# A change to a kernel

A Trainium2 kernel in raw Bass. Each change is traced through the code before it is run; then its result is given, and at the end why.

## The inputs

From the reference program:

~~~python
D_MODEL = 1024
BATCH = 1
SEQ = 512
DEPTH = 1
HEAD_DIM = 64
SWA_Q_HEADS = 8
SWA_KV_HEADS = 2
SWA_WINDOW = 128
FOX_HEADS = 8
BLOCK = 128
ROPE_THETA = 10000.0
N_EXPERTS = 32
TOP_K = 4
D_FF_EXPERT = D_MODEL
SWIGLU_LIMIT = 7.0
SWIGLU_ALPHA = 1.702
EPS = 1e-6
NEG = -1e30
ATTN_SCALE = HEAD_DIM ** -0.5
SWA_Q_W = SWA_Q_HEADS * HEAD_DIM
SWA_KV_W = SWA_KV_HEADS * HEAD_DIM
FOX_W = FOX_HEADS * HEAD_DIM
IN_SPLITS = (SWA_Q_W, SWA_KV_W, SWA_KV_W, FOX_W, FOX_W, FOX_W, FOX_HEADS, 2 * D_MODEL)
IN_W = SWA_Q_W + 2 * SWA_KV_W + 3 * FOX_W + FOX_HEADS + 2 * D_MODEL
kernel_name = "hybrid_swa_sink_fox_moe_block"
_drawn_inputs = setup_inputs
def setup_inputs(seed: int = 0) -> dict:
    key = jax.random.key(seed)
    ks = jax.random.split(key, 24)
    f32 = jnp.float32
    def nrm(k, shape, scale):
        return jax.random.normal(k, shape, f32) * scale
    L = DEPTH
    return {
        "x": nrm(ks[0], (BATCH, SEQ, D_MODEL), 1.0),
        "positions": (jnp.arange(SEQ, dtype=jnp.int32)[None, :]
                      + jax.random.randint(ks[1], (BATCH, 1), 0, 4096, dtype=jnp.int32)),
        "norm1_g": 1.0 + nrm(ks[2], (L, D_MODEL), 0.02),
        "w_in": nrm(ks[3], (L, D_MODEL, IN_W), D_MODEL ** -0.5),
        "b_forget": 3.0 + nrm(ks[4], (L, FOX_HEADS), 0.5),
        "b_gate": nrm(ks[5], (L, 2 * D_MODEL), 0.02),
        "q_norm_swa": 1.0 + nrm(ks[6], (L, HEAD_DIM), 0.02),
        "k_norm_swa": 1.0 + nrm(ks[7], (L, HEAD_DIM), 0.02),
        "sinks": nrm(ks[8], (L, SWA_Q_HEADS), 0.5),
        "q_norm_fox": 1.0 + nrm(ks[9], (L, HEAD_DIM), 0.02),
        "k_norm_fox": 1.0 + nrm(ks[10], (L, HEAD_DIM), 0.02),
        "w_o_swa": nrm(ks[11], (L, SWA_Q_W, D_MODEL), SWA_Q_W ** -0.5),
        "w_o_fox": nrm(ks[12], (L, FOX_W, D_MODEL), FOX_W ** -0.5),
        "w_out": nrm(ks[13], (L, D_MODEL, D_MODEL), D_MODEL ** -0.5),
        "norm2_g": 1.0 + nrm(ks[14], (L, D_MODEL), 0.02),
        "w_router": nrm(ks[15], (L, D_MODEL, N_EXPERTS), D_MODEL ** -0.5),
        "b_router": nrm(ks[16], (L, N_EXPERTS), 0.01),
        "w_gate_up": nrm(ks[17], (L, N_EXPERTS, D_MODEL, 2 * D_FF_EXPERT), D_MODEL ** -0.5),
        "b_gate_up": nrm(ks[18], (L, N_EXPERTS, 2 * D_FF_EXPERT), 0.01),
        "w_down": nrm(ks[19], (L, N_EXPERTS, D_FF_EXPERT, D_MODEL), D_FF_EXPERT ** -0.5),
        "b_down": nrm(ks[20], (L, N_EXPERTS, D_MODEL), 0.01),
    }
def setup_inputs(seed=0):
    import zlib
    import numpy as np
    out = dict(_drawn_inputs(seed))
    spreads = {}
    factors = {'b_gate': 4.408,
     'q_norm_swa': 3.457,
     'k_norm_swa': 3.969,
     'sinks': 31.057,
     'k_norm_fox': 3.563,
     'b_gate_up': 8.0,
     'b_down': 8.0}
    for name, (base, spread) in spreads.items():
        noise = np.random.default_rng([zlib.crc32(name.encode()), seed]).standard_normal(out[name].shape)
        drawn = base * np.exp(spread * noise) if base else spread * noise
        out[name] = __import__('jax').numpy.asarray(drawn.astype(out[name].dtype))
    for name, factor in factors.items():
        out[name] = (out[name] * factor).astype(out[name].dtype)
    return out
~~~

## The kernel

This version passes the check below. Parts that the changes do not touch are left out, as marked.

~~~python
from contextlib import ExitStack
import numpy as np
import concourse.bass as bass
from concourse import mybir
F32 = mybir.dt.float32
F32R = mybir.dt.float32r
BF16 = mybir.dt.bfloat16
I32 = mybir.dt.int32
ALU = mybir.AluOpType
ACT = mybir.ActivationFunctionType
AX = mybir.AxisListType
P = 128
# ... lines 13 to 21 left out
GROUP = 32
N_GROUPS = 3
SLOTS = GROUP * N_GROUPS
# ... lines 25 to 29 left out
def bc(ap, axis, n):
    new = ap.unsqueeze(axis)
    shape = list(new.shape)
    shape[axis] = n
    return new.broadcast_to(shape)
def hybrid_block(nc, x, positions, norm1_g, w_in, b_forget, b_gate, q_norm_swa, k_norm_swa, sinks,
# ... lines 36 to 38 left out
    NB, KD = T // P, D // P
# ... lines 40 to 45 left out
    E, F = w_gate_up.shape[1], w_down.shape[2]
# ... lines 47 to 60 left out
    MAX_EXTRA = T * TOP_K // SMALL - 1
    LEVELS = -(-T // SMALL) - 1
    ITEMS = 2 * E + 2
    PAIRS = E // 2 - 1
    MAX_PAIRS = PAIRS + -(-MAX_EXTRA // 2)
# ... lines 66 to 70 left out
    with ExitStack() as ctx:
# ... lines 72 to 82 left out
            def put(self, name, shape, dt=F32):
                size = int(np.prod(shape[1:])) * (2 if dt == BF16 else 4)
                t = nc.alloc_sbuf_tensor_at(name, shape, dt, offset=self.at)
                Region.offset[name] = self.at
                self.at += (size + 31) // 32 * 32
                assert self.at <= self.end, (name, self.at - self.end)
                return t
        def in_place_of(old, name, shape, dt=F32):
            return nc.alloc_sbuf_tensor_at(name, shape, dt, offset=Region.offset[old])
        K = 1024
        stage, hold = Region(48 * K), Region(48 * K)
        xreg, r1, r2, work, const = Region(16 * K), Region(32 * K), Region(36 * K), Region(10 * K), Region(17 * K)
# ... lines 95 to 123 left out
        hT_h = r1.put("hT_h", [P, KD, T], F32R)
        hT_l = r1.put("hT_l", [P, KD, T], F32R)
        r1.rewind()
        oT_h = r1.put("oT_h", [P, KD, T], F32R)
        oT_l = r1.put("oT_l", [P, KD, T], F32R)
        r1.rewind()
        h2T = r1.put("h2T", [P, KD, T])
        h2n = r1.put("h2n", [P, NB, D])
# ... lines 132 to 136 left out
        xg = r2.put("xg", [SLOTS, D])
        xT = r2.put("xT", [P, KD, SLOTS])
        aT = r2.put("aT", [P, KD, SLOTS])
# ... lines 140 to 161 left out
        r_sb = in_place_of("lgT", "r_sb", [P, 4 * P])
        HN = SWA_H + FOX_H
        ident = const.put("ident", [P, P])
        ident_b = const.put("ident_b", [P, P], BF16)
# ... lines 166 to 175 left out
        first_place = const.put("first_place", [P, ITEMS])
        low_place = const.put("low_place", [P, ITEMS])
        end_place = const.put("end_place", [P, ITEMS])
# ... lines 179 to 188 left out
        g2_near = const.put("g2_near", [P, KD])
# ... lines 190 to 205 left out
        w_rt = const.put("w_rt", [P, KD, E])
# ... lines 207 to 217 left out
        b_dn = [in_place_of("upto", "b_dn0", [P, D // 2]), in_place_of("c_rows", "b_dn1", [P, D // 2])]
        gateT = in_place_of("hs_sum", "gateT", [P, P])
        lg = in_place_of("mask_b", "lg", [P, NB, E])
        r_gt = in_place_of("iota_i", "r_gt", [P, NB, E])
        r_eq = in_place_of("g_sw", "r_eq", [P, NB, E])
        r_in = in_place_of("mx", "r_in", [P, NB, E])
        r_ex = in_place_of("den", "r_ex", [P, NB, E])
        put_even, put_even_b = in_place_of("upto", "put_even", [P, T], F32R), in_place_of("c_rows", "put_even_b", [P, T], F32R)
        put_odd = in_place_of("w_rt", "put_odd", [P, T], F32R)
        token_of = in_place_of("lgT", "token_of", [P, T])
# ... lines 228 to 230 left out
        experts = r2.put("experts", [1, ITEMS], I32)
        pairs = r2.put("pairs", [1, 1], I32)
        idx_g = r2.put("idx_g", [SLOTS, 1], I32)
        row_f = r2.put("row_f", [P, 2])
        put_row = r2.put("put_row", [P, 3])
        row_all = r2.put("row_all", [P, ITEMS, 2])
# ... lines 237 to 267 left out
        sel_f = r2.put("sel_f", [P, NB, SLOTS])
# ... lines 269 to 272 left out
        r1.rewind()
        dn_odd0 = r1.put("dn_odd0", [P, 4 * D])
        act_gu = r1.put("act_gu", [P, 2 * KD, SLOTS])
        act_g, act_u = act_gu[:, 0:KD, :], act_gu[:, KD:, :]
        act_s = r1.put("act_s", [P, KD, SLOTS])
        put_last = in_place_of("act_s", "put_last", [P, T], F32R)
        y_last_hi = in_place_of("act_gu", "y_last_hi", [P, D // 2], F32R)
        y_last_lo = nc.alloc_sbuf_tensor_at("y_last_lo", [P, D // 2], F32R, offset=Region.offset["act_gu"] + 2 * K)
# ... lines 281 to 287 stand in the diff
        SUM_BANKS = slice(6, 8)
        LAST_BANKS = ((6, 2, 0, 5), (7, 3, 1, 4))
        LAST_BLOCKS = tuple((c, h) for h in (0, 1) for c in range(NB - 1)) + ((NB - 1, 0), (NB - 1, 1))
        BIAS_BANKS = (4, 5, 6, 7)
        xT_a = ps[:, 6, 0:5 * SLOTS].rearrange("p (k s) -> p k s", k=5)
        xT_b = ps[:, 7, 0:3 * SLOTS].rearrange("p (k s) -> p k s", k=3)
        list_v = ps[:, 3, 0:10].rearrange("p (a n) -> p a n", a=2)
# ... lines 295 to 304 left out
        def sem(name):
            return ctx.enter_context(nc.semaphore(name))
# ... lines 307 to 347 left out
        row_sum, gates_step = sem("row_sum"), sem("gates_step")
        sel_ready, list_ps, idx_ready, xg_in = sem("sel_ready"), sem("list_ps"), sem("idx_ready"), sem("xg_in")
        xT_ps, xT_ready = sem("xT_ps"), sem("xT_ready")
        gu_used = [sem(f"gu_used{q}") for q in range(KD // 2)]
        bank_done, gu_out, gu_biased = sem("bank_done"), sem("gu_out"), sem("gu_biased")
        g_ready, u_ready, sig_ready, gs_ready = sem("g_ready"), sem("u_ready"), sem("sig_ready"), sem("gs_ready")
        a_ready = sem("a_ready")
        dn_used = [sem(f"dn_used{j}") for j in (0, 1)]
        y_high, y_kept, put_ready = sem("y_high"), sem("y_kept"), sem("put_ready")
        last_down_done, last_high, last_kept = sem("last_down_done"), sem("last_high"), sem("last_kept")
        sums_ps, sums_added, out_done = sem("sums_ps"), sem("sums_added"), sem("out_done")
# ... lines 359 to 364 stand in the diff
            return 3 * i - i // 2
        def lists_before(i):
            return 2 * i - i // 2
        def counted(per_pair, at, pair):
            return at if pair is None else pair * per_pair + at
        def gu_chunk(k):
# ... lines 371 to 375 left out
        def rows_of(i):
            return xT_odd[:, :, :] if i % 2 else xT[:, :, 0:groups(i) * GROUP]
# ... lines 378 to 386 left out
        def turned(s, j):
            bank = ps[:, QKT_BANK[QKT.index((s, j)) % 4], :].rearrange("p (c n) -> p c n", c=NB)
# ... lines 389 to 418 left out
        def _(sp):
            for c in range(NB):
                sp.dma_start(x_tok[:, c, :], x_v[:, c, :]).then_inc(x_in[c], 16)
            sp.dma_start(bgu_rows[:, :], b_gate_up[0]).then_inc(bgu_in, 16)
            for g in range(G_END):
                if g >= 2:
                    sp.wait_ge(split_lo, g - 1)
                dst, s = st_w[:, g % 2], stage_in[g % 2]
                if g < 2 * N_WIDE:
                    c0 = g // 2 * 2 * GW
                    sp.dma_start(st_w_wide[g % 2], w_in_v[:, g % 2 * KH:(g % 2 + 1) * KH, c0:c0 + 2 * GW]).then_inc(s, 16)
                elif g < G_O:
                    c0 = g * GW if g < G_GATE else GATE + (g - G_GATE) * GW
                    sp.dma_start(dst, w_in_v[:, :, c0:c0 + GW]).then_inc(s, 16)
                elif g < G_OUT:
                    c0 = (g - G_O) * GW
                    sp.dma_start(dst[:, 0:4], w_oa_v[:, :, c0:c0 + GW]).then_inc(s, 16)
                    sp.dma_start(dst[:, 4:8], w_ob_v[:, :, c0:c0 + GW]).then_inc(s, 16)
                else:
                    c0 = (g - G_OUT) * GW
                    sp.dma_start(dst, w_out_v[:, :, c0:c0 + GW]).then_inc(s, 16)
                if g == 1:
                    sp.dma_start(wfl[:, :, 0:HF], w_in_v[:, :, FL:FL + HF]).then_inc(wfl_in, 16)
                    sp.dma_start(bf_bc[:, :], b_forget[0].partition_broadcast(P)).then_inc(small_in, 16)
                    sp.dma_start(sink_bc[:, :], sinks[0].partition_broadcast(P)).then_inc(small_in, 16)
                    sp.dma_start(brt[:, :], b_router[0].partition_broadcast(P)).then_inc(small_in, 16)
                    sp.dma_start(g_sw[:, 0, :], q_norm_swa[0].partition_broadcast(P)).then_inc(small_in, 16)
                    sp.dma_start(g_sw[:, 1, :], k_norm_swa[0].partition_broadcast(P)).then_inc(small_in, 16)
                    sp.dma_start(w_rt[:, :, :], w_router[0].rearrange("(k p) e -> p k e", p=P)).then_inc(small_in, 16)
                    with nc.allow_non_contiguous_dma(reason="a few hundred words onto partitions"):
                        sp.dma_start(pos_i[:, :], positions[0].rearrange("(c p) -> p c", p=P)).then_inc(small_in, 16)
                        for a, w in enumerate((q_norm_fox, k_norm_fox)):
                            for half in (0, 1):
                                sp.dma_start(g_fx[half * HD:(half + 1) * HD, a:a + 1],
                                             w[0].rearrange("(d o) -> d o", o=1)).then_inc(small_in, 16)
                        sp.dma_start(g2_near[:, :].rearrange("p (q a) -> p q a", a=2),
                                     norm2_g[0].rearrange("(q p a) -> p q a", p=P, a=2)).then_inc(small_in, 16)
            def load_gu(e, q):
                src = w_gu_v[e, q] if isinstance(e, int) else w_gu_v[bass.ds(e, 1), q].rearrange("a p n -> (a p) n")
                two = gu_head[:, 2 * q:2 * q + 2, :] if q < 3 else gu_tail[:, :, :]
                sp.dma_start(two.rearrange("p a n -> p (a n)"), src).then_inc(gu_in[q], 16)
            def load_dn(e, i, j):
                src = w_dn_v[e, j] if isinstance(e, int) else w_dn_v[bass.ds(e, 1), j].rearrange("a p n -> (a p) n")
                sp.dma_start(dn_chunk(i, j), src).then_inc(dn_in[i % 2][j], 16)
            sp.wait_ge(m_sum, KD)
            for q in range(3):
                load_gu(0, q)
            for c in range(NB):
                for h in (0, 1):
                    sp.dma_start(b_dn[h][c * E:(c + 1) * E, :], b_down[0][:, h * 512:(h + 1) * 512]).then_inc(b_dn_in, 16)
            sp.wait_ge(split_lo, G_END)
            load_gu(0, 3)
            sp.wait_ge(group_done, G_END)
            for j in (0, 1):
                load_dn(0, 0, j)
            for c in range(NB):
                sp.wait_ge(h2_ready, c + 1)
                sp.dma_start(h2_dram[c * P:(c + 1) * P, :], h2n[:, c, :]).then_inc(h2_stored, 16)
            sp.wait_ge(order_ready, 1)
            e1 = sp.value_load(experts[0:1, 1:2], min_val=0, max_val=E - 1)
            for j in (0, 1):
                load_dn(e1, 1, j)
            def gu_free(q, i, pair=None):
                if q < KD // 2 - 1:
                    sp.wait_ge(gu_used[q], counted(2, i, pair))
                else:
                    sp.wait_ge(bank_done, counted(5, groups_before(i), pair))
# ... lines 486 to 502 stand in the diff
                sp.dma_start(out[0, c * P:(c + 1) * P, cols], x_tok[:, c, cols]).then_inc(out_done, 16)
            sp.wait_ge(out_done, 2 * 16 * NB)
        @block.gpsimd
        def _(pool):
            steps = [0]
            def then(ins):
# ... lines 509 to 515 left out
            g.tensor_copy(ident_b[:, :], ident[:, :]).then_inc(ident_done, 1)
# ... lines 517 to 547 left out
            g.memset(limits[:, 0:E:2], float(T - SLOTS))
# ... lines 549 to 561 left out
            for u in range(BLOCKS):
# ... lines 563 to 565 left out
                g.tensor_copy(rden_wide[:, u % 2], bc(rden[:, 8 * u:8 * u + 8], 2, HD)).then_inc(den_ready, 1)
# ... lines 567 to 575 left out
            def gather(i):
                n = 2 * GROUP if i % 2 else SLOTS
                g.indirect_dma_start(out=xg[0:n, :], out_offset=None, in_=h2_dram[:, :],
                                     in_offset=bass.IndirectOffsetOnAxis(ap=idx_g[0:n, 0:1], axis=0)).then_inc(xg_in, 16)
            def put(table, n):
                g.tensor_scalar(table[:, :], token_of[:, :], put_row[:, n:n + 1], None, ALU.is_equal).then_inc(put_ready, 1)
# ... lines 582 to 585 left out
            pool.wait_ge(x_raw, 2)
            gather(2)
            pool.wait_ge(items_ready, 1)
            n_pairs = pool.value_load(pairs[0:1, 0:1], min_val=PAIRS, max_val=MAX_PAIRS)
# ... lines 590 to 596 left out
            with pool.Fori(0, n_pairs) as pair:
                pool.wait_ge(idx_ready, pair * 2 + 4)
                pool.wait_ge(x_raw, pair * 2 + 3)
# ... lines 600 to 602 left out
                g.tensor_copy(put_row[:, 0:1], row_all[:, bass.ds(pair * 2 + 1, 1), 0:1].rearrange("p a n -> p (a n)"))
                g.tensor_copy(put_row[:, 1:3], row_all[:, bass.ds(pair * 2 + 2, 1), :].rearrange("p a n -> p (a n)")).then_inc(row_copied, 1)
# ... lines 605 to 610 left out
                pool.wait_ge(x_raw, pair * 2 + 4)
                pool.sem_inc(turn, 1)
                gather(2)
            pool.wait_ge(a_ready, n_pairs * 2 + 2)
            pool.wait_ge(put_ready, n_pairs * 3 + 3)
            g.tensor_copy(put_row[:, 0:1], row_all[:, bass.ds(n_pairs * 2 + 1, 1), 0:1].rearrange("p a n -> p (a n)")).then_inc(row_copied, 1)
            pool.wait_ge(row_copied, n_pairs + 1)
# ... lines 618 to 620 left out
        def _(act):
# ... lines 622 to 761 left out
            def sigmoid(i, pair=None):
                s = slice(0, groups(i) * GROUP)
                act.wait_ge(g_ready, counted(2, i + 1, pair))
                if i > 0:
                    act.wait_ge(gs_ready, counted(2, i, pair))
                sc.activation(act_s[:, :, s], act_g[:, :, s], ACT.Sigmoid, scale=ALPHA).then_inc(sig_ready, 1)
            def weigh(i, pair=None):
                col = slice(i, i + 1) if pair is None else bass.ds(pair * 2 + i, 1)
                act.wait_ge(dn_used[1], counted(2, i + 1, pair))
                for a in (0,) if i % 2 else (0, 1):
                    ins = sc.activation(y_hi[i % 2 * 2 + a][:, :], ps[:, 5 - a, :], ACT.Identity,
                                        scale=gate_all[:, col, a:a + 1].rearrange("p a n -> p (a n)"))
# ... lines 774 to 776 left out
            n_pairs = act.value_load(pairs[0:1, 0:1], min_val=PAIRS, max_val=MAX_PAIRS)
            act.wait_ge(put_ready, 1)
            with act.Fori(0, n_pairs) as pair:
# ... lines 780 to 782 left out
            weigh(0, n_pairs)
            sigmoid(1, n_pairs)
            for h in (0, 1):
                act.wait_ge(last_down_done, h + 1)
                sc.activation(y_last[h][0][:, :], ps[:, 5 - h, :], ACT.Identity,
                              scale=gate_all[:, bass.ds(n_pairs * 2 + 1, 1), 0:1].rearrange("p a n -> p (a n)")).then_inc(last_high, 1)
        @block.vector
        def _(dve):
# ... lines 791 to 843 left out
            then(v.tensor_tensor(ang[:, :, :], bc(pos_f[:, :], 2, HD // 2), bc(inv[:, :], 1, NB), ALU.mult))
# ... lines 845 to 857 left out
            then(v.tensor_tensor(fl[:, :, :], ps[:, 6, 0:NB * HF].rearrange("p (c h) -> p c h", c=NB),
                                 bc(bf_bc[:, :], 1, NB), ALU.add))
# ... lines 860 to 863 left out
            for g in range(G_GATE, G_O):
# ... lines 865 to 872 left out
                if c == 1:
# ... lines 874 to 877 left out
                    for a in (0, 1):
                        g1, g2 = bc(g_sw[:, a, 0:H2], 1, NB), bc(g_sw[:, a, H2:HD], 1, NB)
# ... lines 880 to 884 left out
                if 2 <= c < NB + 2:
                    c -= 2
                    dve.wait_ge(hs_rstd, c + 1)
                    v.tensor_tensor(heads_f[c], heads_f[c], bc(hs_r[:, c, SWA_H:HN], 2, HD), ALU.mult)
                    then(v.tensor_tensor(heads_a[c], heads_a[c], bc(hs_r[:, c, 0:SWA_H], 2, HD), ALU.mult))
                    for a, h0, h1 in ((0, 0, HQ), (1, HQ, SWA_H)):
                        n = h1 - h0
                        v.tensor_tensor(rot[:, 0, h0:h1, :], heads_a[c][:, h0:h1, :], bc(rope_c[:, a, c, :], 1, n), ALU.mult)
                        v.tensor_tensor(rot[:, 1, h0:h1, 0:H2], heads_a[c][:, h0:h1, H2:HD],
                                        bc(rope_s[:, a, c, 0:H2], 1, n), ALU.mult)
                        then(v.tensor_tensor(rot[:, 1, h0:h1, H2:HD], heads_a[c][:, h0:h1, 0:H2],
                                             bc(rope_s[:, a, c, H2:HD], 1, n), ALU.mult))
# ... lines 897 to 1009 left out
            v.tensor_scalar(row_tab[:, :, :, 0], bc(zeros[:, :], 1, NB), tok_f[:, 0:1], None, ALU.add)
# ... lines 1011 to 1023 left out
            least = bc(top8[:, :, TOP_K - 1], 2, E)
            v.tensor_tensor(r_ex[:, :, :], lg[:, :, :], bc(top8[:, :, 0], 2, E), ALU.subtract).then_inc(r_shifted, 1)
# ... lines 1026 to 1032 left out
            then(v.tensor_tensor(r_in[:, :, :], r_in[:, :, :], bc(need[:, :], 2, E), ALU.is_le))
# ... lines 1034 to 1046 left out
            def item(i, pair):
                return slice(i, i + 1) if pair is None else bass.ds(pair * 2 + i, 1)
# ... lines 1049 to 1054 left out
            def pick(i, e, pair=None):
                dve.wait_ge(list_ps, counted(2, i, pair))
                v.tensor_copy(row_now[:, :, :], row_tab[:, :, bass.ds(e, 1), :].rearrange("p c a t -> p c (a t)"))
                choose(i, bass.ds(e, 1), pair)
            def keep_gates(i, pair=None):
                n = 1 if i % 2 else 2
                own_gates = gate_all[:, item(i, pair), 0:n].rearrange("p a n -> p (a n)")
                then_gates(v.tensor_reduce(own_gates, list_v[:, 0:n, 2:5], AX.X, ALU.add), i, 1, pair)
                then_gates(v.scalar_tensor_tensor(out=own_gates, in0=place_of[:, 0:n], scalar=low_place[:, item(i, pair)],
                                                  in1=own_gates, op0=ALU.is_ge, op1=ALU.mult), i, 2, pair)
                v.scalar_tensor_tensor(out=own_gates, in0=place_of[:, 0:n], scalar=end_place[:, item(i, pair)],
                                       in1=own_gates, op0=ALU.is_lt, op1=ALU.mult)
            def then_gates(ins, i, step, pair):
                ins.then_inc(gates_step, 1)
                dve.wait_ge(gates_step, counted(4, 2 * i + step, pair))
            def index(i, pair=None):
                n = 1 if i % 2 else 2
                dve.wait_ge(list_ps, counted(2, i + 1, pair))
                if i > 1:
                    dve.wait_ge(xg_in, counted(32, 16 * i - 16, pair))
                v.tensor_reduce(row_f[:, 0:n], list_v[:, 0:n, 0:2], AX.X, ALU.add).then_inc(row_sum, 1)
                dve.wait_ge(row_sum, counted(2, i + 1, pair))
                v.tensor_copy(idx_g[0:2 * GROUP, :], row_f[0:2 * GROUP, 0:1])
                if i % 2 == 0:
# ... lines 1079 to 1086 stand in the diff
                dve.wait_ge(xg_in, counted(32, 16 * i, pair))
                if i > 1:
                    dve.wait_ge(bank_done, counted(5, groups_before(i - 1), pair))
                near = xg[:, :].rearrange("s (k p a) -> s p k a", p=P, a=2)
                for n in range(groups(i)):
                    s = slice(n * GROUP, (n + 1) * GROUP)
                    for q in range(4):
                        r = slice(q * GROUP, (q + 1) * GROUP)
                        ins = v.transpose(turned_rows[r, :, s].rearrange("r (k a) s -> r k a s", a=2),
                                          near[s, r].rearrange("s p k a -> s k a p"))
                ins.then_inc(x_raw, 1)
                dve.wait_ge(x_raw, counted(2, i + 1, pair))
                v.tensor_tensor(turned_rows, turned_rows, bc(g2_near[:, :], 2, groups(i) * GROUP), ALU.mult).then_inc(xT_ready, 1)
            def turn_out(i, pair=None):
                if i > 0:
                    dve.wait_ge(a_ready, counted(2, i, pair))
                for n in range(groups(i)):
                    dve.wait_ge(bank_done, counted(5, groups_before(i) + n + 1, pair))
                    ins = v.transpose(act_gu[:, :, n * GROUP:(n + 1) * GROUP].rearrange("p (b k) s -> p b k s", k=4),
                                      ps[:, n, :].rearrange("p (b r k) -> p b k r", b=4, k=4))
                ins.then_inc(gu_out, 1)
            def activate(i, e, pair=None):
                at = bgu[:, e, :] if isinstance(e, int) else bgu[:, bass.ds(e, 1), :].rearrange("p a j -> p (a j)")
                rows = slice(0, groups(i) * GROUP)
                dve.wait_ge(gu_out, counted(2, i + 1, pair))
                v.tensor_tensor(act_gu[:, :, rows], act_gu[:, :, rows], bc(at, 2, groups(i) * GROUP), ALU.add).then_inc(gu_biased, 1)
                dve.wait_ge(gu_biased, counted(2, i + 1, pair))
                v.tensor_scalar(act_g[:, :, rows], act_g[:, :, rows], LIMIT, None, ALU.min).then_inc(g_ready, 1)
                v.tensor_scalar(act_u[:, :, rows], act_u[:, :, rows], LIMIT, -LIMIT, ALU.min, ALU.max).then_inc(u_ready, 1)
                dve.wait_ge(sig_ready, counted(2, i + 1, pair))
                v.tensor_tensor(act_g[:, :, rows], act_g[:, :, rows], act_s[:, :, rows], ALU.mult).then_inc(gs_ready, 1)
                dve.wait_ge(gs_ready, counted(2, i + 1, pair))
                dve.wait_ge(u_ready, counted(2, i + 1, pair))
                if i > 0:
                    dve.wait_ge(dn_used[1], counted(2, i, pair))
                v.scalar_tensor_tensor(out=aT[:, :, rows], in0=act_u[:, :, rows], scalar=1.0, in1=act_g[:, :, rows],
                                       op0=ALU.add, op1=ALU.mult).then_inc(a_ready, 1)
            def keep_low(i, pair=None):
                col = slice(i, i + 1) if pair is None else bass.ds(pair * 2 + i, 1)
                dve.wait_ge(y_high, counted(2, i + 1, pair))
                for a in (0,) if i % 2 else (0, 1):
                    n = i % 2 * 2 + a
                    ins = v.scalar_tensor_tensor(out=y_lo[n][:, :], in0=ps[:, 5 - a, :],
                                                 scalar=gate_all[:, col, a:a + 1].rearrange("p a n -> p (a n)"),
# ... lines 1131 to 1136 left out
            def add_bias(h):
                for c in range(NB):
                    dve.wait_ge(bdn_ps, h * NB + c + 1)
                    v.tensor_tensor(x_tok[:, c, h * 512:(h + 1) * 512], x_tok[:, c, h * 512:(h + 1) * 512],
                                    ps[:, BIAS_BANKS[c], :], ALU.add).then_inc(bdn_out, 1)
# ... lines 1142 to 1154 left out
            v.tensor_tensor(r_gt[:, :, :], r_ex[:, :, :], bc(zsum[:, :], 2, E), ALU.mult).then_inc(gates_ready, 1)
            index(0)
            dve.wait_ge(gates_ready, 1)
            then(v.tensor_copy(row_tab[:, :, :, 2], r_gt[:, :, :]))
            then(v.tensor_tensor(r_ex[:, :, :], r_gt[:, :, :], row_tab[:, :, :, 2], ALU.subtract))
            then(v.tensor_copy(row_tab[:, :, :, 3], r_ex[:, :, :]))
            v.tensor_tensor(row_tab[:, :, :, 4], r_ex[:, :, :], row_tab[:, :, :, 3], ALU.subtract).then_inc(rows0_ready, 1)
# ... lines 1162 to 1174 stand in the diff
            then(v.tensor_reduce(ext[:, :], over[:, :, :], AX.X, ALU.add))
            then(v.tensor_tensor_scan(ext_in[:, :], ext[:, :], zeros[:, :], 0.0, ALU.add, ALU.add))
            then(v.tensor_tensor(ext_ex[:, :], ext_in[:, :], ext[:, :], ALU.subtract))
            then(v.tensor_scalar(ext_ex[:, :], ext_ex[:, :], float(SMALL), None, ALU.mult))
            v.scalar_tensor_tensor(out=ext_ex[:, :], in0=big_row[:, :], scalar=-1.0 * GROUP, in1=ext_ex[:, :],
                                   op0=ALU.mult, op1=ALU.add)
# ... lines 1181 to 1185 left out
            then(v.tensor_reduce(x_low[:, :], from_own[:, :], AX.X, ALU.add))
            then(v.scalar_tensor_tensor(out=x_low[:, :], in0=number, scalar=float(SMALL), in1=x_low[:, :],
                                        op0=ALU.mult, op1=ALU.subtract))
            then(v.tensor_scalar(x_low[:, :], x_low[:, :], float(SMALL), None, ALU.add))
            then(v.tensor_tensor(x_first[:, :], x_low[:, :], x_limit[:, :], ALU.min))
            v.tensor_tensor(x_low[:, :], x_low[:, :], x_first[:, :], ALU.subtract)
# ... lines 1192 to 1200 stand in the diff
            v.tensor_copy(first_place[:, E:2 * E], extra_ps[:, 1, :])
            v.tensor_copy(low_place[:, E:2 * E], extra_ps[:, 2, :])
            v.tensor_scalar(end_place[:, E:2 * E], extra_ps[:, 2, :], float(SMALL), None, ALU.add)
            then(v.tensor_scalar(past[:, :], iota_f[0:1, 0:E:2], ext_in[0:1, E - 1:E], None, ALU.is_lt))
# ... lines 1205 to 1222 stand in the diff
                    later = dve.value_load(experts[0:1, bass.ds(pair * 2 + (i + 2), 1)], min_val=0, max_val=E - 1)
                    pick(i + 2, later, pair)
                    if i == 2:
                        for c in range(NB):
                            add_sums(c, pair * 4 + (c + 1))
                    turn_out(i, pair)
                    turn_rows(i + 1, pair)
                    index(i + 2, pair)
                    keep_gates(i + 2, pair)
                    activate(i, e, pair)
                    keep_low(i - 1, pair)
            keep_low(0, n_pairs)
            e = dve.value_load(experts[0:1, bass.ds(n_pairs * 2 + 1, 1)], min_val=0, max_val=E - 1)
            turn_out(1, n_pairs)
            activate(1, e, n_pairs)
            def keep_last_low(h):
                dve.wait_ge(last_high, h + 1)
                v.scalar_tensor_tensor(out=y_last[h][1][:, :], in0=ps[:, 5 - h, :],
                                       scalar=gate_all[:, bass.ds(n_pairs * 2 + 1, 1), 0:1].rearrange("p a n -> p (a n)"),
                                       in1=y_last[h][0][:, :].bitcast(F32), op0=ALU.mult, op1=ALU.subtract).then_inc(last_kept, 1)
            def add_last(n, c, h):
                cols = slice(h * 512, (h + 1) * 512)
                dve.wait_ge(sums_ps, n_pairs * 4 + (n + 1))
# ... lines 1246 to 1248 left out
            dve.wait_ge(sums_added, n_pairs * 4 + 1)
# ... lines 1250 to 1252 left out
        def _(pe):
# ... lines 1254 to 1307 left out
            def first_half(x, w, k, first=False):
                for c in range(NB):
                    ins = pe.matmul(ps[:, NB + c, :], x[:, k, c * P:(c + 1) * P], w[0][:, k], start=first, stop=False)
# ... lines 1311 to 1354 left out
            with pe.Fori(0, N_GATE // 2 - 1) as pair:
# ... lines 1356 to 1380 left out
            def pair_scores(p):
# ... lines 1382 to 1388 left out
                for a in (0, 1):
# ... lines 1390 to 1393 left out
                    else:
                        m = mask_b[:, :, :].rearrange("p a k -> p (a k)")[:, 2 * P - w:2 * P]
                        pe.matmul(ps[:, bank, 0:w], ident_b[:, :], m, start=True, stop=False)
# ... lines 1397 to 1408 left out
                if fox:
                    for a in (0, 1):
                        ins = pe.matmul(ps[:, (n + a) % 4, w - P:w], ident_b[:, :], mask_b[:, 1, :], start=False, stop=True)
# ... lines 1412 to 1498 left out
            def route(m):
# ... lines 1500 to 1503 left out
                for k in range(2 * m - 2, 2 * m + 2):
                    rows = slice(k % 4 * E, (k % 4 + 1) * E)
                    ins = pe.matmul(ps[rows, 6, :], w_rt[:, k, :], h2T[:, k, :], start=(m == 1), stop=(m == N_OUT - 1))
# ... lines 1507 to 1525 left out
            def keep_warm(n):
                for _ in range(n):
                    pe.matmul(ps[:, 2, :], ones_b[:, :], warm_b[:, :], start=True, stop=True)
            keep_warm(14)
# ... lines 1530 to 1547 left out
            def lists(i, pair=None):
                pe.wait_ge(sel_ready, counted(2, i + 1, pair))
                if i > 0:
                    pe.wait_ge(idx_ready, counted(2, i, pair))
                for a in (0,) if i % 2 else (0, 1):
                    for c in range(NB):
                        ins = pe.matmul(list_v[:, a, :], sel[:, c, a, :], row_now[:, c, :], start=(c == 0), stop=(c == NB - 1))
                ins.then_inc(list_ps, 1)
            def first_rows(ks):
                pe.wait_ge(h2_ready, NB)
                pe.wait_ge(sel_wide, 1)
                for k in ks:
                    dst = xT_a[:, k, :] if k < 5 else xT_b[:, k - 5, :]
                    for c in range(NB):
                        ins = pe.matmul(dst, h2n[:, c, every_second(k)], sel_f[:, c, :], start=(c == 0), stop=(c == NB - 1))
                return ins
# ... lines 1564 to 1577 left out
                sums(((put_odd, 2), (put_even, 0), (put_even_b, 1)), c, pair * 4 + (c + 1)).then_inc(sums_ps, 1)
            def bias_rows(h):
                pe.wait_ge(gateT_ready, 1)
                pe.wait_ge(gates_step, 1)
                pe.wait_ge(b_dn_in, 2 * 16 * NB)
                if h == 1:
                    pe.wait_ge(bdn_out, NB)
# ... lines 1585 to 1595 stand in the diff
                        for j in range(4):
                            ins = pe.matmul(ps[j * GROUP:(j + 1) * GROUP, n, :], rows_of(i)[:, k, n * GROUP:(n + 1) * GROUP],
                                            gu_columns(k, j), start=(k == 0), stop=(k == KD - 1))
                        if k == KD - 1:
                            ins.then_inc(bank_done, 1)
                    if k % 2 and k < KD - 1:
                        ins.then_inc(gu_used[k // 2], 1)
                    if i == 2 and k in SUM_STEPS:
                        pair_sums(SUM_STEPS.index(k), pair)
# ... lines 1605 to 1618 stand in the diff
            def down(i, pair=None):
                pe.wait_ge(a_ready, counted(2, i + 1, pair))
                pe.wait_ge(y_kept, counted(2, i + 1, pair))
                if i == 0:
                    pe.wait_ge(sums_added, counted(4, 1, pair))
                for j in (0, 1):
                    pe.wait_ge(dn_in[i % 2][j], counted(16, i // 2 * 16 + 16, pair))
                    for k in range(4):
                        for u in range(4):
                            ins = pe.matmul(ps[u * GROUP:(u + 1) * GROUP, 5, :],
                                            aT[:, 4 * j + k, u % 2 * GROUP:(u % 2 + 1) * GROUP],
                                            dn_chunk(i, j)[:, k * D + u // 2 * 512:k * D + (u // 2 + 1) * 512],
                                            start=(j == 0 and k == 0), stop=(j == 1 and k == 3))
                    if i % 2 == 0:
                        for k in (0, 2):
                            for u in range(4):
                                ku = k + u % 2
                                ins = pe.matmul(ps[u * GROUP:(u + 1) * GROUP, 4, :], aT[:, 4 * j + ku, 2 * GROUP:],
                                                dn_chunk(i, j)[:, ku * D + u // 2 * 512:ku * D + (u // 2 + 1) * 512],
                                                start=(j == 0 and k == 0), stop=(j == 1 and k == 2))
                    ins.then_inc(dn_used[j], 1)
            keep_warm(7)
            pe.wait_ge(sel_ready, 1)
            for a in (0, 1):
                for c in range(NB):
                    ins = pe.matmul(list_v[:, a, 0:2], sel[:, c, a, :], row_tab[:, c, 0, 0:2], start=(c == 0), stop=(c == NB - 1))
            ins.then_inc(list_ps, 1)
            first_rows(range(1))
            pe.wait_ge(ranked, 1)
            pe.matmul(order_row, tok_f[0:E, 0:1], at_place[:, :], start=True, stop=True)
# ... lines 1649 to 1667 stand in the diff
                    down(i - 1, pair)
            gate_up(1, n_pairs, last=True)
            def begin_sums(c):
                for at, (table, y) in enumerate(((put_odd, 2), (put_even, 0), (put_even_b, 1))):
                    for half in (y_hi[y], y_lo[y]):
                        for h in (0, 1):
# ... lines 1674 to 1681 left out
            pe.wait_ge(y_kept, n_pairs * 2 + 2)
            pe.wait_ge(put_ready, n_pairs * 3 + 3)
            pe.wait_ge(sums_added, n_pairs * 4 + 1)
            for c in range(NB - 1):
                if c == 2:
                    pe.wait_ge(gu_out, n_pairs * 2 + 2)
                begin_sums(c)
            def last_down(h, steps):
                for k2 in steps:
                    if h == 0 and k2 % 2 == 0:
                        pe.wait_ge(dn_in[1][k2 // 2], n_pairs * 16 + 16)
# ... lines 1693 to 1698 left out
            pe.wait_ge(a_ready, n_pairs * 2 + 2)
            last_down(0, range(4)).then_inc(last_down_done, 1)
            last_down(1, range(4)).then_inc(last_down_done, 1)
            pe.wait_ge(put_ready, n_pairs * 3 + 4)
# ... lines 1703 to 1725 left out
~~~

## The check

Each version is built for the chip and then run in the instruction-level simulator with its race detector on. The run must end, and the outputs must be finite and agree with the reference within bounds. A version can fail by a data race, a semaphore race, a deadlock, NaN or inf, wrong values, a read of memory that it has not written, or a refusal by the build. The simulator fills memory that was never written with NaN and refuses most reads of bytes that still belong to an earlier tile.

## Change 1, to the kernel above

~~~diff
--- before.py
+++ after.py
@@ -281,7 +281,7 @@
         y_last_hi1 = nc.alloc_sbuf_tensor_at("y_last_hi1", [P, D // 2], F32R, offset=Region.offset["act_gu"] + 4 * K)
         y_last_lo1 = in_place_of("xT", "y_last_lo1", [P, D // 2], F32R)
         y_last = ((y_last_hi, y_last_lo), (y_last_hi1, y_last_lo1))
-        gate_all = r1.put("gate_all", [P, ITEMS, 2])
+        gate_all = in_place_of("w_rt", "gate_all", [P, ITEMS, 2])
         xT_odd = r1.put("xT_odd", [P, KD, 2 * GROUP])
         ps = ctx.enter_context(nc.psum_tensor("ps", [P, 8, 512], F32))
         SUM_STEPS = (1, 3, 5, 6)
@@ -359,6 +359,7 @@
         row_copied, turn = sem("row_copied"), sem("turn")
         sel_wide = sem("sel_wide")
         x_raw, token_ready = sem("x_raw"), sem("token_ready")
+        rows_half, xT_first = sem("rows_half"), sem("xT_first")
         def groups(i):
             return N_GROUPS - i % 2
         def groups_before(i):
@@ -486,17 +487,20 @@
             for q in range(KD // 2):
                 gu_free(q, 1)
                 load_gu(e1, q)
+            def load_item(e, i, pair):
+                for q in range(KD // 2):
+                    gu_free(q, i, pair)
+                    load_gu(e, q)
+                for j in (0, 1):
+                    sp.wait_ge(dn_used[j], counted(2, i - 1, pair))
+                    load_dn(e, i, j)
+            for i in (2, 3):
+                load_item(sp.value_load(experts[0:1, i:i + 1], min_val=0, max_val=E - 1), i, 0)
             sp.wait_ge(items_ready, 1)
             n_pairs = sp.value_load(pairs[0:1, 0:1], min_val=PAIRS, max_val=MAX_PAIRS)
-            with sp.Fori(0, n_pairs) as pair:
+            with sp.Fori(1, n_pairs) as pair:
                 for i in (2, 3):
-                    e = sp.value_load(experts[0:1, bass.ds(pair * 2 + i, 1)], min_val=0, max_val=E - 1)
-                    for q in range(KD // 2):
-                        gu_free(q, i, pair)
-                        load_gu(e, q)
-                    for j in (0, 1):
-                        sp.wait_ge(dn_used[j], counted(2, i - 1, pair))
-                        load_dn(e, i, j)
+                    load_item(sp.value_load(experts[0:1, bass.ds(pair * 2 + i, 1)], min_val=0, max_val=E - 1), i, pair)
             for n, (c, h) in enumerate(LAST_BLOCKS):
                 sp.wait_ge(sums_added, n_pairs * 4 + (n + 2))
                 cols = slice(h * 512, (h + 1) * 512)
@@ -1079,8 +1083,10 @@
                     v.tensor_copy(idx_g[2 * GROUP:SLOTS, :], row_f[2 * GROUP:SLOTS, 1:2])
                 v.tensor_copy(row_all[:, item(i, pair), 0:n].rearrange("p a n -> p (a n)"), row_f[:, 0:n]).then_inc(idx_ready, 1)
             def move_first_rows():
+                dve.wait_ge(rows_half, 1)
+                v.tensor_tensor(xT[:, 0:5, :], xT_a, bc(g2_near[:, 0:5], 2, SLOTS), ALU.mult).then_inc(xT_first, 1)
+            def move_other_rows():
                 dve.wait_ge(x_raw, 1)
-                v.tensor_tensor(xT[:, 0:5, :], xT_a, bc(g2_near[:, 0:5], 2, SLOTS), ALU.mult)
                 v.tensor_tensor(xT[:, 5:KD, :], xT_b, bc(g2_near[:, 5:KD], 2, SLOTS), ALU.mult).then_inc(xT_ready, 1)
             def turn_rows(i, pair=None):
                 turned_rows = rows_of(i)
@@ -1162,13 +1168,15 @@
             dve.wait_ge(order_ps, 1)
             v.tensor_copy(experts[:, 0:E], order_row).then_inc(order_ready, 1)
             v.tensor_copy(big_row[:, :], big_ps)
-            move_first_rows()
             dve.wait_ge(gates0_ps, 1)
             dve.wait_ge(h2_stored, 16 * NB)
             keep_gates(0)
             dve.wait_ge(order_ready, 1)
             e = dve.value_load(experts[0:1, 1:2], min_val=0, max_val=E - 1)
             pick(1, e)
+            move_first_rows()
+            index(1)
+            keep_gates(1)
             then(v.scalar_tensor_tensor(out=cnt[:, :], in0=big_row[:, :], scalar=-1.0 * GROUP, in1=cnt[:, :],
                                         op0=ALU.mult, op1=ALU.add))
             then(v.tensor_tensor(over[:, :, :], bc(cnt[:, :], 2, LEVELS), bc(levels[:, :], 1, E), ALU.is_gt))
@@ -1192,9 +1200,14 @@
             then(v.tensor_scalar(x_past[:, :], x_expert[:, :], E - 0.5, 2.0 * T, ALU.is_ge, ALU.mult))
             then(v.tensor_tensor(x_low[:, :], x_low[:, :], x_past[:, :], ALU.max))
             v.tensor_scalar(x_expert[:, :], x_expert[:, :], E - 1.0, None, ALU.min).then_inc(extra_ready, 1)
-            index(1)
-            keep_gates(1)
-            add_bias(0)
+            move_other_rows()
+            e = dve.value_load(experts[0:1, 2:3], min_val=0, max_val=E - 1)
+            pick(2, e)
+            turn_rows(1)
+            turn_out(0)
+            index(2)
+            keep_gates(2)
+            activate(0, 0)
             dve.wait_ge(extra_ps_done, 1)
             v.memset(experts[:, 2 * E:ITEMS], 0)
             v.tensor_copy(experts[:, E:2 * E], extra_ps[0:1, 0, :])
@@ -1205,18 +1218,12 @@
             then(v.tensor_reduce(pairs_f[:, :], past[:, :], AX.X, ALU.add))
             v.tensor_scalar(pairs[:, :], pairs_f[:, :], float(PAIRS), None, ALU.add).then_inc(items_ready, 1)
             dve.wait_ge(items_ready, 1)
-            e = dve.value_load(experts[0:1, 2:3], min_val=0, max_val=E - 1)
-            pick(2, e)
-            turn_rows(1)
-            turn_out(0)
-            index(2)
-            keep_gates(2)
-            activate(0, 0)
+            n_pairs = dve.value_load(pairs[0:1, 0:1], min_val=PAIRS, max_val=MAX_PAIRS)
+            add_bias(0)
             add_bias(1)
             dve.wait_ge(bdn_out, 8)
             dve.sem_inc(y_kept, 1)
             dve.sem_inc(sums_added, 1)
-            n_pairs = dve.value_load(pairs[0:1, 0:1], min_val=PAIRS, max_val=MAX_PAIRS)
             with dve.Fori(0, n_pairs) as pair:
                 for i in (1, 2):
                     e = dve.value_load(experts[0:1, bass.ds(pair * 2 + i, 1)], min_val=0, max_val=E - 1)
@@ -1585,11 +1592,16 @@
                 for c in range(NB):
                     pe.matmul(ps[:, BIAS_BANKS[c], :], gateT[c * E:(c + 1) * E, :], b_dn[h][c * E:(c + 1) * E, :],
                               start=True, stop=True).then_inc(bdn_ps, 1)
-            def gate_up(i, pair=None, last=False):
-                pe.wait_ge(xT_ready, counted(2, i + 1, pair))
+            def gate_up(i, pair=None, first=False, last=False):
+                if i == 0:
+                    pe.wait_ge(xT_first, 1)
+                else:
+                    pe.wait_ge(xT_ready, counted(2, i + 1, pair))
                 if i > 0:
                     pe.wait_ge(gu_out, counted(2, i, pair))
                 for k in range(KD):
+                    if i == 0 and k == 5:
+                        pe.wait_ge(xT_ready, 1)
                     if k % 2 == 0:
                         pe.wait_ge(gu_in[k // 2], counted(32, i * 16 + 16, pair))
                     for n in range(groups(i)):
@@ -1605,14 +1617,15 @@
                     if last and k == 3:
                         down(0, pair)
                     if i == 0 and k == 1:
-                        lists(1)
-                    if i == 0 and k in (2, 5):
-                        bias_rows(k // 4)
-                    if i == 0 and k == 3:
+                        first_rows(range(6, KD)).then_inc(x_raw, 1)
+                    if first and k == 3:
                         extras()
+                        bias_rows(0)
+                    if first and k == 5:
+                        bias_rows(1)
             def extras():
                 pe.wait_ge(extra_ready, 1)
-                pe.wait_ge(gates_step, 3)
+                pe.wait_ge(gates_step, 5)
                 for a, col in enumerate((x_expert, x_first, x_low)):
                     ins = pe.matmul(extra_ps[:, a, :], col[:, :].broadcast_to([E, P]), eyes[0:E, :], start=True, stop=True)
                 ins.then_inc(extra_ps_done, 1)
@@ -1649,19 +1662,27 @@
             pe.matmul(big_ps, big_col[:, :].broadcast_to([E, P]), eyes[0:E, :], start=True, stop=True).then_inc(order_ps, 1)
             pe.wait_ge(gates_ready, 1)
             pe.transpose(ps[:, 5, 0:P], r_gt[:, :, :].rearrange("p c e -> p (c e)"), ident[:, :]).then_inc(gateT_ps, 1)
-            first_rows(range(1, KD)).then_inc(x_raw, 1)
+            first_rows(range(1, 3))
             pe.wait_ge(rows0_ready, 1)
             pe.wait_ge(idx_ready, 1)
             for a in (0, 1):
                 for c in range(NB):
                     ins = pe.matmul(list_v[:, a, 2:5], sel[:, c, a, :], row_tab[:, c, 0, 2:5], start=(c == 0), stop=(c == NB - 1))
             ins.then_inc(gates0_ps, 1)
-            keep_warm(6)
+            first_rows(range(3, 5)).then_inc(rows_half, 1)
+            first_rows(range(5, 6))
+            lists(1)
             gate_up(0)
             lists(2)
+            gate_up(1, 0, first=True)
+            down(0, 0)
+            lists(3, 0)
+            gate_up(2, 0)
+            lists(4, 0)
+            down(1, 0)
             pe.wait_ge(items_ready, 1)
             n_pairs = pe.value_load(pairs[0:1, 0:1], min_val=PAIRS, max_val=MAX_PAIRS)
-            with pe.Fori(0, n_pairs) as pair:
+            with pe.Fori(1, n_pairs) as pair:
                 for i in (1, 2):
                     gate_up(i, pair)
                     lists(i + 2, pair)
~~~

### Trace

1. Hunks in order.
 - `gate_all` leaves `r1` and takes the offset of `w_rt` in `const`. `xT_odd` moves down in `r1`.
 - New semaphores `rows_half` and `xT_first`.
 - SP: items 2 and 3 are loaded before `items_ready`, and the loop starts at 1.
 - DVE: the first-row move is split (`xT[:, 0:5]` from bank 6, the rest from bank 7).
 - DVE: `index(1)` and `keep_gates(1)` move ahead of the `cnt` computation, and item 2's work and `activate(0, 0)` move ahead of the item list. `add_bias(0)` moves later.
 - PE `gate_up`: split wait, `first_rows(6..7)` inside item 0, `extras` and `bias_rows` inside item 1, gate `gates_step` 5.
 - PE: pair 0 is unrolled and its loop starts at 1.

2. Does the new home of `gate_all` have another tenant? `w_rt` is `[P, KD, E]`, 8*32*4 = 1024 bytes. `gate_all` is `[P, ITEMS, 2]` with ITEMS = 2*32+2 = 66, so 528 bytes. It fits, but there is also `put_odd = in_place_of("w_rt", "put_odd", [P, T], F32R)`, which is 512*4 = 2048 bytes from the same `Region.offset["w_rt"]`. `in_place_of` reserves nothing, so the build has no check on this overlap among the printed lines. Bytes 0 to 527 belong to both names. Item i's gates lie at bytes 8i to 8i+7, exactly where tokens 2i and 2i+1 of `put_odd` lie.

3. Are the two lives disjoint? Gates of item 0 are written by `keep_gates(0)` before the loop, and gates of later items by `keep_gates(i + 2, pair)` inside it. ACT reads them in `weigh`, DVE in `keep_low`. The last reads come after the loop: `gate_all[:, bass.ds(n_pairs * 2 + 1, 1), 0:1]`. `put_odd` is a matmul operand of the sums, `((put_odd, 2), (put_even, 0), (put_even_b, 1))`, with index `pair * 4 + (c + 1)`, so it is in use in every pair. `put` is a GpSimd `tensor_scalar` over all 512 columns with `ALU.is_equal`. Inside the pool loop, `put_row[:, 0:1]` is filled from item 2*pair+1 and `put_row[:, 1:3]` from item 2*pair+2, which gives the three tables, and `put_ready` rises by three per pair. The lives interleave.

4. Does some wait order the accesses? Pair 0: pool waits for `idx_ready` 4, which `index(3, 0)` gives, and `x_raw` 3, which `turn_rows(2, 0)` gives earlier in the same DVE trip. DVE runs `keep_gates(3, 0)` immediately after `index(3, 0)`, writing bytes 24 to 27. Neither printed wait covers that. Lines 600 to 602 and 605 to 610 are left out and could hold a wait for the old sums to be consumed. Such a wait could cover `keep_gates(3)`, so the test continues with later accesses.

5. In the trip i = 2 of pair 0, DVE does `add_sums`, `turn_out(2)`, `turn_rows(3)`, `index(4)`, then `keep_gates(4)` at bytes 32 to 39. A wait that only frees `put_odd` from the previous sums would not include this. ACT meanwhile reads gates in `weigh` on the strength of `dn_used[1]`, and `keep_low` reads on `y_high`. These printed waits name no table of GpSimd. The engines have separate streams and are ordered only by semaphores, as the architecture page of the Trainium skill states. Before the change `gate_all` had its own bytes in `r1`, so no wait was needed for this pair of names.

6. Could a complete ordering exist and make it harmless? No. Even then a table of 0s and 1s replaces gates still to be read. The gate of item 2*pair+2, kept in this pair, is read by `weigh` in the next; the table for the next sums is written between or beside those accesses. Ordering would leave wrong gates, not a correct result.

7. Why the move at all: would the old place clash? `h2n` follows `h2T` (16 KiB) in `r1`, so it covers 16384 to 32767. Old `gate_all` sat after 16384+6144+3072 = 25600, inside `h2n`, and `keep_gates(0)` now runs while `first_rows` still read `h2n`. The new place removes that clash and makes the one in step 2. `act_gu` and `xT_odd` also lie there, but `turn_rows(1)` and `turn_out(0)` follow `move_other_rows`, whose `dve.wait_ge(x_raw, 1)` comes after the last `first_rows` matmul. That closes.

8. Can the start hang before the loop? PE gives `rows_half` before `gate_up(0)`. DVE then gives `xT_first`. `lists(1)` needs `sel_ready` 2 from `pick(1)`, issued earlier, and `idx_ready` 1. `index(1)` needs `list_ps` 2, which `lists(1)` gives. At k = 1 PE gives `x_raw` 1; `move_other_rows` gives `xT_ready` 1 before k = 5 needs it. These close without a cycle.

9. `gate_up(1, 0, first=True)` needs `xT_ready` 2 and `gu_out` 1. `extras` needs `gates_step` 5, which is step 1 of `keep_gates(2)` (2*2+1). `bias_rows(1)` needs `bdn_out` 4 from `add_bias(0)`, which follows `extra_ps_done`, given by `extras`. `down(0, 0)` needs `y_kept` 1 and `sums_added` 1, raised after `add_bias(1)`. No cycle in these lines. `activate(0, 0)` now comes before `items_ready` and needs `sig_ready` 1; whether `sigmoid(0)` precedes a wait on `items_ready` stands in lines left out at 774 to 776, so a hang there stays open but unshown.

10. Banks: `first_rows(5)` and later write bank 7 while DVE reads bank 6 (`xT_a` holds k below 5), so they differ. `gate_up(0)` writes banks 0 to 2. `bias_rows` reuses 6 and 7 at item 1, after `xT_ready` 2, hence after both moves. SP's items 2 and 3 lie in `experts[:, 0:E]`, ready at `order_ready`; the pair-0 counts are `counted(2, i, 0)` as before. PE's unrolled pair 0 repeats the loop body, and the loops from 1 continue the counts.

11. Weighing: the start-up rearrangement shows no certain fault. The shared bytes of `gate_all` and `put_odd` are certain, with GpSimd writing all 512 columns while DVE writes and ACT reads gates. The forecast is a data race in the pair loop. Wrong values would follow where an unseen wait orders the pair, and a hang on `sigmoid(0)` is the lesser alternative.

Verdict before the run: it fails with a data race (chance of passing: 4 in 100).

### Result

The version read memory that it had not written, or went out of bounds.

~~~text
RuntimeError: Attempt to read data for sbuf tensor gate_all_215 (id: 172) accessed memory that's potentially conflicting with
  - put_odd_165 (line 91, 
~~~

## Trying a fix

Steps 2 and 3 found it: the read of `gate_all_215` (id 172) meets bytes of `put_odd_165`; the message breaks off after line 91. The repair returns `gate_all` to `r1` and holds the three early gates in `first_place[:, E:E + 3]`, unused until the extras, until `h2n` is free.

~~~diff
--- before.py
+++ after.py
@@ -282,5 +282,5 @@
         y_last_lo1 = in_place_of("xT", "y_last_lo1", [P, D // 2], F32R)
         y_last = ((y_last_hi, y_last_lo), (y_last_hi1, y_last_lo1))
-        gate_all = in_place_of("w_rt", "gate_all", [P, ITEMS, 2])
+        gate_all = r1.put("gate_all", [P, ITEMS, 2])
         xT_odd = r1.put("xT_odd", [P, KD, 2 * GROUP])
         ps = ctx.enter_context(nc.psum_tensor("ps", [P, 8, 512], F32))
@@ -1063,5 +1063,8 @@
             def keep_gates(i, pair=None):
                 n = 1 if i % 2 else 2
-                own_gates = gate_all[:, item(i, pair), 0:n].rearrange("p a n -> p (a n)")
+                if i < 2:
+                    own_gates = first_place[:, E + 2 * i:E + 2 * i + n]
+                else:
+                    own_gates = gate_all[:, item(i, pair), 0:n].rearrange("p a n -> p (a n)")
                 then_gates(v.tensor_reduce(own_gates, list_v[:, 0:n, 2:5], AX.X, ALU.add), i, 1, pair)
                 then_gates(v.scalar_tensor_tensor(out=own_gates, in0=place_of[:, 0:n], scalar=low_place[:, item(i, pair)],
@@ -1202,4 +1205,5 @@
             v.tensor_scalar(x_expert[:, :], x_expert[:, :], E - 1.0, None, ALU.min).then_inc(extra_ready, 1)
             move_other_rows()
+            then(v.tensor_copy(gate_all[:, 0:2, :].rearrange("p i a -> p (i a)")[:, 0:3], first_place[:, E:E + 3]))
             e = dve.value_load(experts[0:1, 2:3], min_val=0, max_val=E - 1)
             pick(2, e)
~~~

`gate_all` gets bytes of its own again, and its first write follows `x_raw` 1, after the last matmul on `h2n`. The three held gates are copied before DVE overwrites columns E to 2E, and no printed semaphore count changes. A left-out use of those columns, or a left-out `then` that is not usable there, would break it. A hang at `sigmoid(0)` or a race among the moved start-up lines may have been hidden; passing is somewhat likelier than not. Chance of passing: 66 in 100.

The patched version passed the check.

The run confirms that the start-up rearrangement passes once `gate_all` has its own bytes; it was not run on a chip. The patch cures the overlap and gives up only the new place of `gate_all`, at the price of one more copy. That columns E to E + 2 of `first_place` are unused until the extras was a guess at left-out lines. The copy and the held gates were not tested apart.

## Why change 1 failed

The rule stands in the text of the check: most reads of bytes that still belong to an earlier tile are refused. `in_place_of` passes on an offset and reserves nothing, so two names at one offset are safe only when no write through one name falls between a write through the other and a read that still needs it.

Before the change `gate_all` had bytes of its own in `r1`, apart from `put_odd`, and `keep_gates(0)` came after `move_first_rows`, whose wait on `x_raw` let the reads of `h2n` finish.

A chip would be harmed by the code's own aliasing (not run): gates read back as 0 or 1, and gate writes spoil `put_odd`.

The trace in hindsight. Steps 2 and 3 found the right bytes and the interleaved lives, but step 11 chose the wrong failure. It forecast a data race because no wait named in steps 4 and 5 orders `keep_gates(3)` and `keep_gates(4)` against the table writes of pair 0. Step 4 itself allowed that omitted lines might order the accesses, and its "Neither printed wait", like step 5's "These printed waits", covers printed lines alone, so a race was never established.

Step 6 held the deciding point, "Ordering would leave wrong gates", then step 11 turned it into wrong values. The check's refusal of such a read applies even when the accesses are ordered, and it comes ahead of any value comparison.

Step 6 also miscounts one item: with i in (1, 2), `keep_gates(i + 2, pair)` keeps items 2*pair+3 and 2*pair+4, so the gate of item 2*pair+2 was kept one pair earlier, or before the loop for item 2. Step 3 likewise leaves out `keep_gates(1)` and `keep_gates(2)` before the loop. Neither slip changes the overlap or the interleaved lives. Step 10 is wrong that PE's unrolled pair 0 repeats the loop body: the loop issues `lists(i + 2, pair)` before `down(i - 1, pair)`, while the unrolled code issues `down(0, 0)` before `lists(3, 0)`. The patched version keeps that order and passes.

Step 9 left a possible hang at `sigmoid(0)` open; the patched version keeps the same rearrangement and does not hang. In step 7 the clash with `h2n` recounts correctly: 16384 + 6144 + 3072 = 25600. The patched version meets it with the copy after `x_raw` 1.

To carry over. When a buffer is moved onto another's offset with `in_place_of`, list every other name whose bytes overlap it and compare lives to the last read. If a read follows the other name's write with no write through its own name to those bytes in between, this check refuses it in most cases, even where semaphores order the two.
